# A change to a kernel

A Trainium2 kernel in Tile for eight cores. Each change is traced through the code before it is run; then its result is given, and at the end why.

## The reference

~~~python
import jax, jax.numpy as jnp
from jax import lax
import numpy as np
D_MODEL = 1024
BATCH = 1
SEQ = 256
DEPTH = 2
D_MIX = D_MODEL
CONV_CH = D_MIX // 2
SGU_CH = D_MIX - CONV_CH
CONV_GROUPS = 8
SGU_HEADS = 4
SGU_HEAD_DIM = SGU_CH // SGU_HEADS
CONV_WIDTH = 31
CHUNK = 128
D_IN = 2 * CONV_CH + 2 * SGU_CH
D_FF = 2816
N_EXPERTS = 8
TOP_K = 2
N_DENSE = (DEPTH + 1) // 2
N_MOE = DEPTH // 2
EPS = 1e-6
kernel_name = "hybrid_conv_gmlp_moe_block"
def rms_norm(x, g):
    xf = x.astype(jnp.float32)
    y = xf * lax.rsqrt(jnp.mean(xf * xf, axis=-1, keepdims=True) + EPS)
    return (y * g.astype(jnp.float32)).astype(x.dtype)
def group_layer_norm(x, n_groups, g, b):
    shp = x.shape
    xf = x.astype(jnp.float32).reshape(shp[:-1] + (n_groups, shp[-1] // n_groups))
    mu = jnp.mean(xf, axis=-1, keepdims=True)
    var = jnp.mean(jnp.square(xf - mu), axis=-1, keepdims=True)
    y = ((xf - mu) * lax.rsqrt(var + EPS)).reshape(shp)
    return (y * g.astype(jnp.float32) + b.astype(jnp.float32)).astype(x.dtype)
def causal_depthwise_conv(c, w, b):
    y = lax.conv_general_dilated(
        c, w, window_strides=(1,), padding=[(CONV_WIDTH - 1, 0)],
        dimension_numbers=('NWC', 'WIO', 'NWC'), feature_group_count=c.shape[-1])
    return y + b
def hybrid_mixer(h, w_in, conv_w, conv_b, conv_ng, conv_nb, sgu_ng, sgu_nb, sgu_w, sgu_b, w_out):
    B, S, _ = h.shape
    z = jnp.einsum('bsd,de->bse', h, w_in)
    a, gate, u, v = jnp.split(z, [CONV_CH, 2 * CONV_CH, 2 * CONV_CH + SGU_CH], axis=-1)
    c = a * jax.nn.sigmoid(gate)
    c = causal_depthwise_conv(c, conv_w, conv_b)
    c = jax.nn.silu(group_layer_norm(c, CONV_GROUPS, conv_ng, conv_nb))
    u = jax.nn.gelu(u, approximate=False)
    v = group_layer_norm(jax.nn.gelu(v, approximate=False), SGU_HEADS, sgu_ng, sgu_nb)
    n_chunks = S // CHUNK
    vc = v.reshape(B, n_chunks, CHUNK, SGU_HEADS, SGU_HEAD_DIM)
    mask = jnp.tril(jnp.ones((CHUNK, CHUNK), dtype=bool))
    ws = jnp.where(mask[None], sgu_w, jnp.zeros((), sgu_w.dtype))
    sp = jnp.einsum('hts,bnshd->bnthd', ws, vc) + jnp.transpose(sgu_b)[None, None, :, :, None]
    g_out = u * sp.reshape(B, S, SGU_CH)
    y = jnp.concatenate([c, g_out], axis=-1)
    return jnp.einsum('bse,ed->bsd', y, w_out)
def swiglu(h, wg, wu, wd):
    return jnp.einsum('...f,fd->...d', jax.nn.silu(h @ wg) * (h @ wu), wd)
def moe_swiglu(h, router, wg, wu, wd):
    B, S, D = h.shape
    ht = h.reshape(B * S, D)
    logits = jnp.einsum('td,de->te', ht, router).astype(jnp.float32)
    top_vals, top_idx = lax.top_k(logits, TOP_K)
    gates = jax.nn.softmax(top_vals, axis=-1)
    dense_gate = jnp.sum(jax.nn.one_hot(top_idx, N_EXPERTS, dtype=jnp.float32) * gates[..., None], axis=1)
    dense_gate = dense_gate.astype(h.dtype)
    out = jnp.zeros_like(ht)
    for e in range(N_EXPERTS):
        out = out + dense_gate[:, e:e + 1] * swiglu(ht, wg[e], wu[e], wd[e])
    return out.reshape(B, S, D)
def setup_float32(seed: int = 0) -> dict:
    key = jax.random.key(0)
    ks = jax.random.split(key, 24)
    nrm = lambda k, shp, s: jax.random.normal(k, shp, jnp.float32) * s
    L = DEPTH
    return {
        "x": nrm(ks[0], (BATCH, SEQ, D_MODEL), 1.0),
        "norm_mix": 1.0 + nrm(ks[1], (L, D_MODEL), 0.05),
        "w_in": nrm(ks[2], (L, D_MODEL, D_IN), D_MODEL ** -0.5),
        "conv_w": nrm(ks[3], (L, CONV_WIDTH, 1, CONV_CH), CONV_WIDTH ** -0.5),
        "conv_b": nrm(ks[4], (L, CONV_CH), 0.02),
        "conv_ng": 1.0 + nrm(ks[5], (L, CONV_CH), 0.05),
        "conv_nb": nrm(ks[6], (L, CONV_CH), 0.02),
        "sgu_ng": 1.0 + nrm(ks[7], (L, SGU_CH), 0.05),
        "sgu_nb": nrm(ks[8], (L, SGU_CH), 0.02),
        "sgu_w": nrm(ks[9], (L, SGU_HEADS, CHUNK, CHUNK), CHUNK ** -0.5),
        "sgu_b": 1.0 + nrm(ks[10], (L, SGU_HEADS, CHUNK), 0.1),
        "w_out": nrm(ks[11], (L, D_MIX, D_MODEL), D_MIX ** -0.5),
        "norm_ffn": 1.0 + nrm(ks[12], (L, D_MODEL), 0.05),
        "ffn_wg": nrm(ks[13], (N_DENSE, D_MODEL, D_FF), D_MODEL ** -0.5),
        "ffn_wu": nrm(ks[14], (N_DENSE, D_MODEL, D_FF), D_MODEL ** -0.5),
        "ffn_wd": nrm(ks[15], (N_DENSE, D_FF, D_MODEL), D_FF ** -0.5),
        "moe_router": nrm(ks[16], (N_MOE, D_MODEL, N_EXPERTS), D_MODEL ** -0.5),
        "moe_wg": nrm(ks[17], (N_MOE, N_EXPERTS, D_MODEL, D_FF), D_MODEL ** -0.5),
        "moe_wu": nrm(ks[18], (N_MOE, N_EXPERTS, D_MODEL, D_FF), D_MODEL ** -0.5),
        "moe_wd": nrm(ks[19], (N_MOE, N_EXPERTS, D_FF, D_MODEL), D_FF ** -0.5),
        "norm_final": 1.0 + nrm(ks[20], (D_MODEL,), 0.05),
    }
def reference_float32(x, norm_mix, w_in, conv_w, conv_b, conv_ng, conv_nb, sgu_ng, sgu_nb, sgu_w, sgu_b,
              w_out, norm_ffn, ffn_wg, ffn_wu, ffn_wd, moe_router, moe_wg, moe_wu, moe_wd, norm_final):
    for l in range(DEPTH):
        h = rms_norm(x, norm_mix[l])
        x = x + hybrid_mixer(h, w_in[l], conv_w[l], conv_b[l], conv_ng[l], conv_nb[l],
                             sgu_ng[l], sgu_nb[l], sgu_w[l], sgu_b[l], w_out[l])
        h = rms_norm(x, norm_ffn[l])
        i = l // 2
        if l % 2 == 0:
            x = x + swiglu(h, ffn_wg[i], ffn_wu[i], ffn_wd[i])
        else:
            x = x + moe_swiglu(h, moe_router[i], moe_wg[i], moe_wu[i], moe_wd[i])
    return rms_norm(x, norm_final)
_drawn_inputs = setup_float32
def setup_float32(seed=0):
    import zlib
    import numpy as np
    out = dict(_drawn_inputs(seed))
    spreads = {}
    factors = {'conv_nb': 3.632, 'sgu_nb': 3.929}
    for name, (base, spread) in spreads.items():
        noise = np.random.default_rng([zlib.crc32(name.encode()), seed]).standard_normal(out[name].shape)
        drawn = base * np.exp(spread * noise) if base else spread * noise
        out[name] = __import__('jax').numpy.asarray(drawn.astype(out[name].dtype))
    for name, factor in factors.items():
        out[name] = (out[name] * factor).astype(out[name].dtype)
    return out
def setup_inputs():
    return {k: jnp.asarray(v).astype(jnp.bfloat16) for k, v in setup_float32(0).items()}
def reference(**inputs):
    out = reference_float32(**{k: v.astype(jnp.float32) for k, v in inputs.items()})
    return jax.tree.map(lambda v: v.astype(jnp.bfloat16), out)
~~~

## The kernel

This version passes the check below. Parts that the changes do not touch are left out, as marked.

~~~python
import numpy as np
import concourse.bass as bass
from concourse import mybir
from concourse.masks import make_identity, make_upper_triangular
BF = mybir.dt.bfloat16
F32 = mybir.dt.float32
I32 = mybir.dt.int32
U32 = mybir.dt.uint32
AF = mybir.ActivationFunctionType
OP = mybir.AluOpType
G = [list(range(8))]
EPS = 1e-6
# ... lines 13 to 36 left out
def _body(tc, ins, outs):
    nc = tc.nc
    ET = mybir.EngineType
    sy, ac, ve, pe, gp = nc.sync, nc.scalar, nc.vector, nc.tensor, nc.gpsimd
    with tc.sbuf_pool(name="const", bufs=1) as cp, tc.sbuf_pool(name="wk", bufs=1) as wk, \
            tc.sbuf_pool(name="wt", bufs=1) as wt, tc.psum_pool(name="ps", bufs=4) as pp, tc.psum_pool(name="pg", bufs=1) as gpool:
        def ps(dt=F32):
            n = 512 if dt == F32 else 1024
            return pp.tile([128, n], dt, name="b")
        gbk = [gpool.tile([128, 512], F32, name=f"g{j}") for j in range(4)]
        gps = [gbk[j // 2][:, (j % 2) * 256:(j % 2) * 256 + 256] for j in range(8)]
        xin = wk.tile([128, 2, 1024], BF, name="xin", tag="A")
# ... lines 49 to 51 left out
        vpid = ve.partition_id()
        voff = (vpid % 2) * 64
# ... lines 54 to 56 left out
        def load_win(l, after=None, v=None):
# ... lines 58 to 62 left out
            for lo, col, m in parts if v is None else parts[3:] if v else parts[:3]:
                d = sy.dma_start(out=w[:, :, lo:lo + m], in_=src[:, :, bass.ds(col, m)])
# ... lines 65 to 67 left out
        def load_wou(l, after=None):
            wo = wt.tile([128, 1024], BF, name=f"wou{l}", tag="wou")
            wou.append(wo)
            d = sy.dma_start(out=wo[0:64, :], in_=ins["w_out"][l][bass.ds(pid * 64, 64), :])
            if after is not None:
                gate(d, after)
            sy.dma_start(out=wo[64:128, :], in_=ins["w_out"][l][bass.ds(pid * 64 + 512, 64), :])
# ... lines 75 to 81 left out
        epst = cp.tile([128, 1], F32, name="epst")
        ve.memset(epst[:], EPS)
        cwv = ins["conv_w"][:].rearrange("l j o c -> l j (o c)")
        pn = wk.tile([16, 128], BF, name="pn", tag="mcs")
        ac.dma_start(out=pn[:], in_=ins["norm_mix"][:].rearrange("l (k p) -> (l k) p", p=128))
        ac.activation(dmy[:, 0:1], dmy[:, 1:2], AF.Abs_reciprocal_sqrt)
        ac.dma_start(out=pv[32:63, 0:64], in_=cwv[0])
        ac.dma_start(out=pv[32:47, 64:128], in_=cwv[0, 16:31])
        ac.dma_start(out=pv[16:18, 0:64], in_=ins["conv_b"][:])
# ... lines 91 to 93 left out
        xow = [wk.tile([32, 512], BF, name=f"xow{x}", tag=f"pay{x}") for x in range(2)]
# ... lines 95 to 100 left out
        sy.dma_start(out=snb[:], in_=ins["sgu_nb"][:].rearrange("(o l) d -> o l d", o=1).broadcast_to([128, 2, 64]))
# ... lines 102 to 113 left out
        for x in range(2):
            sy.dma_start(out=xow[x][:], in_=ins["x"][0][bass.ds(pid * 32, 32), x * 512:(x + 1) * 512])
# ... lines 116 to 124 left out
        idn = cp.tile([128, 128], BF, name="idn")
        make_identity(nc, idn[:])
        one = cp.tile([128, 128], BF, name="one")
        gp.memset(one[:], 1.0)
        idf = cp.tile([128, 128], F32, name="idf")
        make_identity(nc, idf[:])
# ... lines 131 to 136 left out
        for h in range(2):
            gp.affine_select(out=cen[64 * h:64 * h + 64, :], in_=cen[64 * h:64 * h + 64, :], compare_op=OP.not_equal,
# ... lines 139 to 141 left out
        om = cp.tile([128, 128], BF, name="om")
        gp.memset(om[:], 1.0 / 1024)
        upi = cp.tile([128, 128], BF, name="upi")
        make_upper_triangular(nc, upi[:], 1.0, diag=True)
        ups = cp.tile([128, 128], BF, name="ups")
        make_upper_triangular(nc, ups[:], 1.0, diag=False)
# ... lines 148 to 151 left out
        cnti = cp.tile([1, 4], I32, name="cnti")
        def table(f):
            ac.activation(dmy[:, 0:1], dmy[:, 1:2], f)
        def warm(n, bank=0):
            for _ in range(n):
                pe.matmul(gps[bank].rearrange("p (a b) -> p a b", a=2), lhsT=idn[:],
                          rhs=idn[:].unsqueeze(1).broadcast_to([128, 2, 128]), start=True, stop=True)
        moe_q = []
        wgs, wus, wds = ins["moe_wg"][0], ins["moe_wu"][0], ins["moe_wd"][0]
        for e in range(2):
            hv = [(0, 704), (704, 1408)]
            order = [(k, h) for k in range(8) for h in hv] if e == 0 else [(k, h) for h in hv for k in range(8)]
            for k, (c0, c1) in order:
                moe_q.append((0.546, mwg[e][:, k, c0:c1], wgs[e][k * 128:(k + 1) * 128, c0:c1]))
                moe_q.append((0.546, mwu[e][:, k, c0:c1], wus[e][k * 128:(k + 1) * 128, c0:c1]))
# ... lines 167 to 169 left out
                    n = min(st, 11 - q)
                    moe_q.append((0.794 * n * (c[1] - c[0]) / 1024, (e, q, c), wds[e][q * 128:(q + n) * 128, c[0]:c[1]].rearrange("(k p) d -> p k d", p=128)))
        def feed(t, after=None):
            first = True
            while moe_q and t >= moe_q[0][0]:
                cost, dst, src = moe_q.pop(0)
                t -= cost
                if isinstance(dst, tuple):
                    e, q, c = dst
                    if e == 1 and q // 3 >= len(mwd[1]):
                        mwd[1].append(wt.tile([128, 3, 1024], BF, name=f"mwd1_{q // 3}", tag=("wg0", "wu0", "wd0", "mwd1_3")[q // 3]))
                    dst = mwd[e][q // 3][:, q % 3:q % 3 + src.shape[1], c[0]:c[1]]
                d = sy.dma_start(out=dst, in_=src)
                if after is not None and first:
                    gate(d, after)
                first = False
        def evac(i, out, in_):
# ... lines 187 to 198 stand in the diff
            tg = {"b": "ag0", "d": "ag1"}[name]
            al = [wk.tile([128, 8, 128], BF, name=f"ag{name}{x}", tag=f"{tg}{x}") for x in "AB"]
            with tc.collective(replica_groups=G, shared_outs=[r[:] for r in al], sems=2, stream=name) as cc:
                inc = []
                for x in range(2):
                    if kmajor:
                        dst = al[x][:].rearrange("p r f -> p (r f)").rearrange("p (k n) -> p k n", k=4)
                        inc.append(cc.remote_dma_broadcast_einops(dst, mine[x][:].rearrange("p (k t) -> p k t", t=32), remote_sem=cc.sems[x], repeat="R p k t -> S p k (R t)"))
                    else:
                        inc.append(cc.remote_dma_broadcast_einops(al[x][:], mine[x][:], remote_sem=cc.sems[x], repeat="R p f -> S p R f"))
# ... lines 209 to 247 stand in the diff
        def evac_bank(j, sv):
            last[0] = evac(j, sv[j // 2][:, 2 * (j % 2):2 * (j % 2) + 2], gbk[j][:].rearrange("p (i s t) -> p i s t", i=2, t=32))
        def mixer(l, hT, hC, R=None, r0=None):
            w = win[l]
            pg, pau = ps(), ps()
            pvs = [ps(), ps()]
            def mm_g(k):
                pe.matmul(pg[0:64, 0:256], lhsT=w[:, k, 128:192], rhs=hT(k), start=(k == 0), stop=(k == 7))
            def mm_au(k):
                pe.matmul(pau[:, 0:256], lhsT=w[:, k, 0:128], rhs=hT(k), start=(k == 0), stop=(k == 7))
            def mm_v(k, n):
                pe.matmul(pvs[n][:, 0:128], lhsT=hC(k, n), rhs=w[:, k, 192:320], start=(k == 0), stop=(k == 7))
            th = wk.tile([64, 256], F32, name=f"th{l}", tag="mA")
            vg = wk.tile([128, 2, 128], F32, name=f"vg{l}", tag="mB")
            if R is not None:
                for k in range(4):
                    mm_g(k)
                pR = R()
# ... lines 266 to 269 left out
                ve.tensor_tensor(out=pgR[:], in0=pg[0:64, 0:256], in1=Rb[0:64, :], op=OP.mult)
                ac.activation(th[:], pgR[:], AF.Tanh, scale=0.5)
# ... lines 272 to 275 left out
                for n in range(2):
                    for k in range(8):
                        mm_v(k, n)
                    ac.activation(vg[:, n, :], pvs[n][:, 0:128], AF.Gelu, scale=r0[:, n:n + 1])
            else:
# ... lines 281 to 286 left out
                ac.activation(th[:], pg[0:64, 0:256], AF.Tanh, scale=0.5)
                for k in range(4, 8):
                    mm_au(k)
                for n in range(2):
                    for k in range(8):
                        mm_v(k, n)
                    ac.activation(vg[:, n, :], pvs[n][:, 0:128], AF.Gelu)
            ug = wk.tile([128, 256], F32, name=f"ug{l}", tag="mC")
            if R is not None:
                th2 = wk.tile([64, 256], F32, name="th2", tag="mD")
                ve.scalar_tensor_tensor(out=th2[:], in0=th[:], scalar=1.0, in1=Rb[0:64, :], op0=OP.add, op1=OP.mult)
                for t0, t1 in ((0, 136), (136, 256)):
                    ve.tensor_tensor(out=cpad[0:64, 30 + t0:30 + t1], in0=th2[:, t0:t1], in1=pau[0:64, t0:t1], op=OP.mult)
                    ve.tensor_tensor(out=cpad[64:128, 14 + t0:14 + t1], in0=th2[:, t0:t1], in1=pau[0:64, t0:t1], op=OP.mult)
                ve.tensor_tensor(out=ug[64:128, :], in0=pau[64:128, 0:256], in1=Rb[64:128, :], op=OP.mult)
                ac.activation(ug[64:128, :], ug[64:128, :], AF.Gelu)
                wst0()
                bc0()
            else:
                for t0, t1 in ((0, 136), (136, 256)):
                    ve.scalar_tensor_tensor(out=cpad[0:64, 30 + t0:30 + t1], in0=th[:, t0:t1], scalar=1.0, in1=pau[0:64, t0:t1], op0=OP.add, op1=OP.mult)
                    ve.scalar_tensor_tensor(out=cpad[64:128, 14 + t0:14 + t1], in0=th[:, t0:t1], scalar=1.0, in1=pau[0:64, t0:t1], op0=OP.add, op1=OP.mult)
                ac.activation(ug[64:128, :], pau[64:128, 0:256], AF.Gelu)
            table(AF.Abs_reciprocal_sqrt)
            pc = ps()
# ... lines 312 to 322 left out
            ac.activation(rv[:], mv[:, :, 1], AF.Abs_reciprocal_sqrt, bias=epst[:])
            sq = wk.tile([64, 256], BF, name=f"csq{l}", tag="mcs")
            ac.activation(sq[:], pc[0:64, 0:256], AF.Square, bias=bc[l][:])
            for n in range(2):
                ve.tensor_scalar(out=vh[:, n, :], in0=vg[:, n, bass.ds(voff, 64)], scalar1=mv[:, n, 0:1], scalar2=rv[:, n:n + 1], op0=OP.subtract, op1=OP.mult)
            if R is not None:
                post_conv()
            psp = ps()
            yT = wk.tile([128, 256], BF, name=f"yT{l}", tag="myT")
            pvv = ps()
            pe.matmul(pvv[0:64, 0:256], lhsT=o64[:], rhs=sq[:], start=True, stop=True)
            for n in range(2):
                pe.matmul(psp[64:128, n * 128:(n + 1) * 128], lhsT=vh[:, n, :], rhs=wsT[l][:], start=True, stop=True)
            warm((12, 13)[l])
            rc = wk.tile([64, 256], F32, name=f"rc{l}", tag="mA")
            ac.activation(rc[:], pvv[0:64, 0:256], AF.Abs_reciprocal_sqrt, bias=epst[0:64, :])
            t2 = wk.tile([128, 2, 128], F32, name=f"t2{l}", tag="mB")
            ve.scalar_tensor_tensor(out=t2[64:128], in0=psp[64:128, 0:256].rearrange("p (n t) -> p n t", n=2),
                                    scalar=par2[64:128, 24 + l:25 + l], in1=Bt[l][64:128, :].unsqueeze(1).broadcast_to([64, 2, 128]),
                                    op0=OP.mult, op1=OP.add)
            ve.tensor_tensor(out=yT[64:128, :], in0=t2[64:128].rearrange("p n t -> p (n t)"), in1=ug[64:128, :], op=OP.mult)
            tt = wk.tile([64, 256], F32, name=f"tt{l}", tag="mD")
            ve.scalar_tensor_tensor(out=tt[:], in0=pc[0:64, 0:256], scalar=bc[l][:], in1=rc[:], op0=OP.add, op1=OP.mult)
            ac.activation(yT[0:64, :], tt[:], AF.Silu, bias=par2[0:64, 26 + l:27 + l], scale=par2[0:64, 24 + l:25 + l])
            send, sv = send_tile(f"m{l}")
            for j in range(4):
                for i in range(2):
                    pe.matmul(bank(j, i), lhsT=wou[l][:, (2 * j + i) * 128:(2 * j + i + 1) * 128], rhs=yT[:], start=True, stop=True)
                evac_bank(j, sv)
            table(AF.Abs_reciprocal_sqrt)
            return send
        warm(4)
        ssq = wk.tile([128, 2], F32, name="ssq")
        junk = wk.tile([128, 2, 1024], BF, name="junk", tag="B")
        for c in range(2):
            ac.activation(junk[:, c, :], xin[:, c, :], AF.Square, accum_out=ssq[:, c:c + 1])
        r0 = wk.tile([128, 2], F32, name="r0")
        ac.activation(r0[:], ssq[:], AF.Abs_reciprocal_sqrt, bias=epst[:], scale=1.0 / 1024)
        table(AF.Gelu)
        par = cp.tile([128, 64], F32, name="par")
        par2 = cp.tile([128, 64], F32, name="par2")
        gffn = [par2[:, 0:8], par2[:, 8:16]]
        gfin = par2[:, 16:24]
        hT0 = wk.tile([128, 8, 256], BF, name="hT0", tag="C")
        parn = cp.tile([128, 16], F32, name="parn")
        gmix = [parn[:, 0:8], parn[:, 8:16]]
        ppn = gps[6].bitcast(BF)
        pe.transpose(ppn[:, 0:16], pn[:], idn[0:16, 0:16])
        ve.tensor_copy(parn[:], ppn[:, 0:16])
        for c in range(2):
            for x in range(2):
                p = ps(BF)
                for k in range(4):
                    pe.transpose(p[:, k * 128:(k + 1) * 128], xin[:, c, (4 * x + k) * 128:(4 * x + k + 1) * 128], idn[:])
                ve.tensor_tensor(out=hT0[:, 4 * x:4 * x + 4, c * 128:(c + 1) * 128], in0=p[:, 0:512].rearrange("p (k t) -> p k t", k=4),
                                 in1=gmix[0][:, 4 * x:4 * x + 4].unsqueeze(2).broadcast_to([128, 4, 128]), op=OP.mult)
        ppv = gps[2].bitcast(BF)
        pe.transpose(ppv[:, 0:64], pv[:], idn[0:64, 0:64])
        dg = wk.tile([128, 2, 128], F32, name="dg", tag="nxg")
        for n in range(2):
            ve.tensor_scalar(out=dg[:, n, :], in0=idn[:], scalar1=r0[:, n:n + 1], scalar2=None, op0=OP.mult)
        ve.tensor_copy(par[:], ppv[:, 0:64])
        warm(4)
# ... lines 386 to 389 left out
        def build_cw(l):
            eng = gp
            eng.tensor_tensor(out=cw[l][:], in0=cen[:].unsqueeze(1).broadcast_to([128, 16, 64]),
                              in1=(par, par2)[l][:, 32:48].unsqueeze(2).broadcast_to([128, 16, 64]), op=OP.mult)
# ... lines 394 to 396 left out
        def consts0(l):
# ... lines 398 to 400 left out
            return lambda: ve.tensor_tensor(out=bc[l][:], in0=par[0:64, 16 + l:17 + l], in1=pb[0:64, 0:1], op=OP.subtract)
        def consts1(l):
            pt = gps[2].bitcast(BF)
            pe.transpose(pt[:, 0:128], sgw[:, l, :], idn[:])
            return lambda: ve.tensor_tensor(out=wsT[l][:], in0=pt[:, 0:128], in1=upi[:], op=OP.mult)
        def consts2(l):
            pB = gps[3]
            pe.matmul(pB[64:128, 0:128], lhsT=snb[:, l, :], rhs=wsT[l][:], start=True, stop=False)
            pe.matmul(pB[64:128, 0:128], lhsT=one[0:1, 0:64], rhs=sgb[0:1, l, :], start=False, stop=True)
# ... lines 410 to 417 left out
        def post_conv():
            consts2(0)
            ppw = gps[6].bitcast(BF)
            pe.transpose(ppw[:, 0:64], pw[:], idn[0:64, 0:64])
            ve.tensor_copy(par2[:], ppw[:, 0:64])
        feed(1.1)
        send = mixer(0, lambda k: hT0[:, k, :], lambda k, n: hT0[:, k, n * 128:(n + 1) * 128], R=bcast_r, r0=r0)
        recv = a2a(send, "a")
        pxo = ps(BF)
        for k in range(8):
            pe.transpose(pxo[:, k * 32:(k + 1) * 32], xow[k // 4][:, (k % 4) * 128:(k % 4) * 128 + 128], idn[0:32, 0:32])
        xT = wk.tile([128, 256], F32, name="xT0", tag="xn0")
        ve.tensor_copy(xT[:], pxo[:, 0:256])
        rtf = cp.tile([128, 8, 8], F32, name="rtf")
        prt = gps[4].bitcast(BF)
        for e in range(8):
            pe.transpose(prt[:, e * 8:(e + 1) * 8], rtr[:, :, e], idn[0:8, 0:8])
        ve.tensor_copy(rtf[:], prt[:, 0:64].rearrange("p (e k) -> p k e", e=8))
        pr = residual(xT)
# ... lines 437 to 443 stand in the diff
        a1 = [t[:].rearrange("p s (k t) -> p k s t", t=32) for t in ag1]
        load_win(1, last[0], True)
        load_wou(1)
        feed(7.7)
        bc1 = consts0(1)
        wst1 = consts1(1)
        bc1()
        wst1()
        warm(8)
        act = wk.tile([128, 3, 256], BF, name="act0", tag="C")
        kk = [128, 128, 96]
        def gu(f, pq, k0, k1):
            m = kk[f]
            for u, wsrc in enumerate((wg0, wu0)):
                for k in range(k0, k1):
                    pe.matmul(pq[u][0:m, 0:256], lhsT=wsrc[:, k, f * 128:f * 128 + m], rhs=a1[k // 4][:, k % 4], start=(k == 0), stop=(k == 7))
        def glu(f, pq):
            m = kk[f]
            sg = wk.tile([128, 256], F32, name=f"sg{f}", tag=f"sgm{f}")
            ac.activation(sg[0:m, :], pq[0][0:m, 0:256], AF.Silu)
            ve.tensor_tensor(out=act[0:m, f, :], in0=sg[0:m, :], in1=pq[1][0:m, 0:256], op=OP.mult)
        pq = [[ps(), ps()], [ps(), ps()], [gbk[2], gbk[3]]]
# ... lines 466 to 473 left out
        send, sv = send_tile("f")
        fl = ps()
# ... lines 476 to 479 left out
            for q in range(2):
                down(j, 0, q)
        for j in range(4):
            for q in range(2 if j < 2 else 0, 3):
                down(j, 0, q)
            if j == 3:
                ac.copy(sv[1][:, 2], bank(3, 0).rearrange("p (s t) -> p s t", t=32))
            for q in range(3):
                down(j, 1, q)
            if j == 3:
                last[0] = ac.copy(sv[1][:, 3], fl[:, 0:256].rearrange("p (s t) -> p s t", t=32))
            if j < 3:
                evac_bank(j, sv)
        table(AF.Abs_reciprocal_sqrt)
        recv = a2a(send, "c")
        feed(2.8, last[0])
# ... lines 496 to 502 stand in the diff
        feed(10.7, last[0])
        consts2(1)
        warm(12)
        a2v = [t[:].rearrange("p r f -> p (r f)").rearrange("p (k n) -> p k n", k=4) for t in a2]
        send = mixer(1, lambda k: a2v[k // 4][:, k % 4], lambda k, n: a2v[k // 4][:, k % 4, n * 128:(n + 1) * 128])
        recv = a2a(send, "e")
# ... lines 509 to 574 stand in the diff
        def load_shapes(i, engines):
            for eng, et in engines:
                _, v = nc.values_load_multi_w_load_instructions(cnt[0:1, i:i + 2], engines=(et,), min_val=1, max_val=256,
                                                                skip_runtime_bounds_check_because="a count of 0/1 flags over 256 tokens, clamped from below when written")
                eng.move_shape([eng.shape_register(i), eng.shape_register(i + 1)], [[(1, v[0])], [(1, v[1])]])
                if i == 2 and eng is pe:
                    eng.move_shape([eng.shape_register(6), eng.shape_register(7)], [[(1, (v[0] + 1) // 2)], [(1, (v[1] + 1) // 2)]])
                    for e in range(2):
                        nE[(eng, "t2", e)] = eng.shape_register(6 + e)
                for e in range(2):
                    nE[(eng, e) if i == 0 else (eng, "b2", e)] = eng.shape_register(i + e)
        def build_p(e):
            for c in range(2):
                ve.tensor_scalar(out=P[:, c, e, :], in0=iot[:], scalar1=po[:, 2 * c + e:2 * c + e + 1], scalar2=mf[:, c, e:e + 1], op0=OP.is_equal, op1=OP.mult)
        build_p(0)
        load_shapes(0, ((pe, ET.PE), (ac, ET.Activation), (ve, ET.DVE)))
        hse = [wk.tile([128, 8, 256], BF, name="hs0", tag="A"), wk.tile([128, 8, 256], BF, name="hs1", tag="B")]
# ... lines 592 to 599 left out
        def dyn_copy(i, e, out, in_):
            if i % 2 == 0:
                ve.tensor_copy(out.shape_from_register(nE[(ve, e)]), in_.shape_from_register(nE[(ve, e)]))
            else:
                ac.activation(out.shape_from_register(nE[(ac, e)]), in_.shape_from_register(nE[(ac, e)]), AF.Copy)
        def gather(e):
            r = nE[(pe, e)]
            for j in range(4):
                p = ps()
                for i in range(2):
                    k = 2 * j + i
                    for c in range(2):
                        pe.matmul(p[:, i * 256:(i + 1) * 256].shape_from_register(r), lhsT=hall[k // 4][:, c, (k % 4) * 128:(k % 4) * 128 + 128],
                                  rhs=P[:, c, e, :].shape_from_register(r), start=(c == 0), stop=(c == 1))
                for i in range(2):
                    dyn_copy(i, e, hse[e][:, 2 * j + i, :], p[:, i * 256:(i + 1) * 256])
        aTs = [wk.tile([128, 11, 256], BF, name=f"aT{e}", tag="C" if e == 0 else "Cx") for e in range(1)]
        def gate_up(e, f, aT):
            r = nE[(pe, e)]
            p = [gps[2 * (f % 4)], gps[2 * (f % 4) + 1]]
            for u, wsrc in enumerate((mwg[e], mwu[e])):
                for k in range(8):
                    pe.matmul(p[u].shape_from_register(r), lhsT=wsrc[:, k, f * 128:(f + 1) * 128],
                              rhs=hse[e][:, k, :].shape_from_register(r), start=(k == 0), stop=(k == 7))
            sg = sgt[f % 3]
            ac.activation(sg[:].shape_from_register(nE[(ac, e)]), p[0].shape_from_register(nE[(ac, e)]), AF.Silu)
# ... lines 626 to 631 stand in the diff
        def build_g():
            for e in range(2):
                p = ps(BF)
                for b in range(2):
                    for c in range(2):
                        pe.transpose(p[:, b * 256 + c * 128:b * 256 + c * 128 + 128], PG[:, c, e, b * 128:(b + 1) * 128], idn[:])
                for b in range(2):
                    evac(b, Gm[:, e, b, :].rearrange("p (q c) -> p c q", c=2), p[:, b * 256:(b + 1) * 256].rearrange("p (c q) -> p c q", c=2))
        def down_j(e, aT, yd, j, split=None):
            r = nE[(pe, e)]
            for i in range(2):
                k = 2 * j + i
                o = split[i] if split else bank(j, i)
                for f in range(11):
                    pe.matmul(o.shape_from_register(r), lhsT=mwd[e][f // 3][:, f % 3, k * 128:(k + 1) * 128],
                              rhs=aT[:, f, :].shape_from_register(r), start=(f == 0), stop=(f == 10))
                if split:
                    evac(i + 1, yd[:, k, :], o)
            if not split:
                evac(j, yd[:, 2 * j:2 * j + 2, :], gbk[j][:].rearrange("p (i t) -> p i t", i=2))
        def slotmajor(e, j, yd):
            for b in range(2):
                p = ps(BF)
                for i in range(2):
                    o, w = p[:, i * 128:(i + 1) * 128], idn[:]
# ... lines 657 to 662 left out
                else:
                    r = nE[(ac, "b2", e)]
                    ac.activation(o.shape_from_register(r), q.shape_from_register(r), AF.Copy)
        def comb(e, b, o, k, first, last):
# ... lines 667 to 670 left out
            pe.matmul(o, lhsT=ys[e][b][:, k * 128:(k + 1) * 128], rhs=q, start=first, stop=last)
        def comb_k(o, k):
            comb(0, 0, o, k, True, False)
            comb(0, 1, o, k, False, False)
            comb(1, 0, o, k, False, False)
            comb(1, 1, o, k, False, True)
# ... lines 677 to 679 left out
        ve.tensor_scalar(out=n2[:], in0=po[0:1, 4:6], scalar1=128.5, scalar2=255.0, op0=OP.is_gt, op1=OP.mult)
        ve.tensor_scalar(out=cnt[0:1, 2:4], in0=n2[:], scalar1=1.0, scalar2=None, op0=OP.add)
        aT = aTs[0]
        for f in range(11):
            gate_up(0, f, aT)
            if f == 1:
                build_pg()
            if f == 6:
                build_g()
        gather(1)
        yd0 = wk.tile([128, 8, 256], BF, name="yd0", tag="A")
        for j in range(4):
            down_j(0, aT, yd0, j)
        load_shapes(2, ((pe, ET.PE), (ac, ET.Activation)))
        aT = wk.tile([128, 11, 256], BF, name="aT1", tag="C")
        for f in range(11):
            gate_up(1, f, aT)
            if 1 <= f <= 4:
# ... lines 698 to 710 stand in the diff
                      rhs=aT[:, f, :].shape_from_register(r1), start=start, stop=(f == 10))
        oA = [gbk[0], gbk[1], gbk[2], gbk[3], pz[0], pz[1]]
        o3 = pz[2:4]
        def down_3(f0, f1):
            for f in range(f0, f1):
                for i in range(2):
                    down_f(f, 6 + i, o3[i][:, 0:256], f == 0)
        def slot_j(j, bk):
            p = bk[:].bitcast(BF)
            for b in range(2):
                for i in range(2):
                    o, w = p[:, b * 256 + i * 128:b * 256 + (i + 1) * 128], idn[:]
                    if b == 1:
                        o, w = (t.shape_from_register(nE[(pe, "t2", 1)]) for t in (o, w))
                    pe.matmul(o, lhsT=yd1[:, 2 * j + i, b * 128:(b + 1) * 128], rhs=w, is_transpose=True, start=True, stop=True)
            ve.tensor_copy(ys[1][0][:, j * 256:(j + 1) * 256], p[:, 0:256])
            r = nE[(ac, "b2", 1)]
            ac.activation(ys[1][1][:, j * 256:(j + 1) * 256].shape_from_register(r), p[:, 256:512].shape_from_register(r), AF.Copy)
        for f in range(11):
            for k in range(6):
                down_f(f, k, oA[k][:, 0:256], f == 0)
        for k in range(6):
            dyn_copy(k, 1, yd1[:, k, :], oA[k][:, 0:256])
        down_3(0, 6)
        slot_j(0, gbk[0])
        slot_j(1, gbk[1])
# ... lines 737 to 763 stand in the diff
                cc.wait_inc(cc.sems[x], inc[x], acquire=[fall[x][:]])
        for x in range(2):
            (sy, ac)[x].dma_start(out=outs[0][0].rearrange("(q c) d -> q c d", c=2)[:, :, x * 512:(x + 1) * 512], in_=fall[x][:])
~~~

## The check

Each version is built for the chip and then run in the instruction-level simulator with its race detector on. The run must end, and the outputs must be finite and agree with the reference within bounds. A version can fail by a data race, a semaphore race, a deadlock, NaN or inf, wrong values, a read of memory that it has not written, or a refusal by the build. The simulator fills memory that was never written with NaN and refuses most reads of bytes that still belong to an earlier tile. Tile gives a tile its slot at its first write; tiles of one tag take their slots in the order in which the code first writes them, while other ready work may be reordered; a deadlock over slots is found when the kernel is built. The race detector takes semaphore waits and drains, with what follows from them, as order. Queue order serves between TensorE's matmuls and transposes, except in the row-tile case below; on another engine it does not order a compute instruction's write after an earlier compute instruction's read, whatever the distance. It also counts as data races, when nothing orders them, two engines on one PSUM bank and 32-partition quadrant, reads included; two matmuls from different row tiles of one tiling mode into one bank and quadrant; and two Pool instructions in which different Q7 cores both read or both write the same 16 partitions, the cores being counted from each operand's start partition. A wait on an engine's compute instruction covers its earlier compute instructions. Most reads of SBUF or PSUM bytes last written under another tensor's name are refused, padding included.

## Change 1, to the kernel above

~~~diff
--- before.py
+++ after.py
@@ -187,12 +187,15 @@
             if i % 2 == 0:
                 return ve.tensor_copy(out, in_)
             return ac.copy(out, in_)
-        def a2a(send, name, K=4):
+        HALF = ((0, 4), (4, 8))
+        THIRD = ((0, 4), (4, 6), (6, 8))
+        def a2a(send, name, cuts=HALF):
             tg = {"a": "recv0", "c": "recv1", "e": "recv0", "z": "recv1"}[name]
-            recv = [wk.tile([128, 8, 32 * m], BF, name=f"recv{name}{x}", tag=f"{tg}{x}") for x, m in (("A", K), ("B", 8 - K))]
-            with tc.collective(replica_groups=G, shared_outs=[r[:] for r in recv], sems=2, stream=name) as cc:
-                inc = [cc.remote_dma_broadcast_einops(recv[x][:], send[x][:], remote_sem=cc.sems[x], rearrange="R p S f -> S p R f") for x in range(2)]
-                for x in range(2):
+            recv = [wk.tile([128, 8, 32 * (k1 - k0)], BF, name=f"recv{name}{x}", tag=f"{tg}{x}") for x, (k0, k1) in zip("ABC", cuts)]
+            n = len(cuts)
+            with tc.collective(replica_groups=G, shared_outs=[r[:] for r in recv], sems=n, stream=name) as cc:
+                inc = [cc.remote_dma_broadcast_einops(recv[x][:], send[x][:], remote_sem=cc.sems[x], rearrange="R p S f -> S p R f") for x in range(n)]
+                for x in range(n):
                     cc.wait_inc(cc.sems[x], inc[x], acquire=[recv[x][:]])
             return recv
         def allgather(mine, name, kmajor=False):
@@ -209,39 +212,51 @@
                 for x in range(2):
                     cc.wait_inc(cc.sems[x], inc[x], acquire=[al[x][:]])
             return al
-        def residual(xold, K=4):
+        def residual(xold):
             p = [ps(), ps()]
-            for x, (k0, k1) in enumerate(((0, K), (K, 8))):
-                pe.matmul(p[x][:, 0:32 * (k1 - k0)], lhsT=idf[:], rhs=xold[:, 32 * k0:32 * k1], start=True, stop=False)
+            for x in range(2):
+                pe.matmul(p[x][:, 0:128], lhsT=idf[:], rhs=xold[:, x * 128:(x + 1) * 128], start=True, stop=False)
             return p
-        def sum_norm(recv, p, g, name, want, K=4):
+        def add_parts(recv, p, g, name, cuts=HALF, dt=F32):
             sq = wk.tile([128, 256], BF, name="sq" + name, tag="nsq")
-            xg = wk.tile([128, 8, 32], F32, name="xg" + name, tag="nxg")
-            pm = ps()
-            for x, (k0, k1) in enumerate(((0, K), (K, 8))):
-                px = p[x][:, 0:32 * (k1 - k0)]
+            xg = wk.tile([128, 8, 32], dt, name="xg" + name, tag="nxg")
+            for (k0, k1), r in zip(cuts, recv):
+                x, c0 = k0 // 4, 32 * (k0 % 4)
                 for s in range(8):
-                    pe.matmul(px, lhsT=idn[:], rhs=recv[x][:, s, :], start=False, stop=(s == 7))
-                ac.activation(sq[:, 32 * k0:32 * k1], px, AF.Square)
-                ve.tensor_tensor(out=xg[:, k0:k1, :], in0=px.rearrange("p (k t) -> p k t", t=32),
-                                 in1=g[:, k0:k1].unsqueeze(2).broadcast_to([128, k1 - k0, 32]), op=OP.mult)
-            for k in range(8):
-                pe.matmul(pm[:, 0:32], lhsT=om[:], rhs=sq[:, k * 32:(k + 1) * 32], start=(k == 0), stop=(k == 7))
-            rs = wk.tile([128, 32], F32, name="rs" + name, tag="nrs")
-            ac.activation(rs[:], pm[:, 0:32], AF.Abs_reciprocal_sqrt, bias=epst[:])
-            h = [wk.tile([128, 128], want, name=f"h{name}{x}", tag=f"nh{x}") for x in range(2)]
-            for x in range(2):
-                last[0] = ve.tensor_tensor(out=h[x][:].rearrange("p (k t) -> p k t", t=32), in0=xg[:, 4 * x:4 * x + 4, :],
-                                           in1=rs[:].unsqueeze(1).broadcast_to([128, 4, 32]), op=OP.mult)
+                    pe.matmul(p[x][:, c0:c0 + 32 * (k1 - k0)], lhsT=idn[:], rhs=r[:, s, :], start=False, stop=(s == 7 and k1 % 4 == 0))
+                if k1 % 4 == 0:
+                    ac.activation(sq[:, x * 128:(x + 1) * 128], p[x][:, 0:128], AF.Square)
+                    ve.tensor_tensor(out=xg[:, 4 * x:4 * x + 4, :], in0=p[x][:, 0:128].rearrange("p (k t) -> p k t", t=32),
+                                     in1=g[:, 4 * x:4 * x + 4].unsqueeze(2).broadcast_to([128, 4, 32]), op=OP.mult)
+            return sq, xg
+        def saver(p, name):
             def save():
                 xn = wk.tile([128, 256], F32, name="x" + name, tag="xn" + str(int(name) % 2))
                 for x in range(2):
                     ve.tensor_copy(xn[:, x * 128:(x + 1) * 128], p[x][:, 0:128])
                 return xn
-            return save, h
+            return save
+        def sum_norm(recv, p, g, name):
+            pm = ps()
+            sq, xg = add_parts(recv, p, g, name)
+            for k in range(8):
+                pe.matmul(pm[:, 0:32], lhsT=om[:], rhs=sq[:, k * 32:(k + 1) * 32], start=(k == 0), stop=(k == 7))
+            rs = wk.tile([128, 32], F32, name="rs" + name, tag="nrs")
+            ac.activation(rs[:], pm[:, 0:32], AF.Abs_reciprocal_sqrt, bias=epst[:])
+            h = [wk.tile([128, 128], BF, name=f"h{name}{x}", tag=f"nh{x}") for x in range(2)]
+            for x in range(2):
+                last[0] = ve.tensor_tensor(out=h[x][:].rearrange("p (k t) -> p k t", t=32), in0=xg[:, 4 * x:4 * x + 4, :],
+                                           in1=rs[:].unsqueeze(1).broadcast_to([128, 4, 32]), op=OP.mult)
+            return saver(p, name), h
+        def rstd_tok(sq, pm, name):
+            for k in range(8):
+                pe.matmul(pm[0:32, 0:1], lhsT=sq[:, k * 32:(k + 1) * 32], rhs=om[:, 0:1], start=(k == 0), stop=(k == 7))
+            rs = wk.tile([32, 1], F32, name="rt" + name, tag="nrs")
+            ac.activation(rs[:], pm[0:32, 0:1], AF.Abs_reciprocal_sqrt, bias=epst[0:32, :])
+            return rs
         last = [None]
-        def send_tile(name, K=4):
-            send = [wk.tile([128, 8, 32 * m], BF, name=f"send{name}{x}", tag=f"send{x}" if m <= 4 else "A") for x, m in enumerate((K, 8 - K))]
+        def send_tile(name, cuts=HALF):
+            send = [wk.tile([128, 8, 32 * (k1 - k0)], BF, name=f"send{name}{x}", tag=f"send{x}") for x, (k0, k1) in enumerate(cuts)]
             return send, [t[:].rearrange("p s (k t) -> p k s t", t=32) for t in send]
         def bank(j, i):
             return gps[2 * j + i]
@@ -437,7 +452,7 @@
         warm(2)
         load_win(1, last[0], False)
         feed(1.1)
-        sv1, h1 = sum_norm(recv, pr, gffn[0], "1", BF)
+        sv1, h1 = sum_norm(recv, pr, gffn[0], "1")
         table(AF.Silu)
         x1 = sv1()
         ag1 = allgather(h1, "b")
@@ -496,7 +511,7 @@
         build_cw(1)
         pr = residual(x1)
         warm(8)
-        sv2, h2 = sum_norm(recv, pr, gmix[1], "2", BF)
+        sv2, h2 = sum_norm(recv, pr, gmix[1], "2")
         table(AF.Gelu)
         x2 = sv2()
         a2 = allgather(h2, "d", True)
@@ -509,66 +524,70 @@
         feed(4.9, last[0])
         pr = residual(x2)
         warm(10)
-        sv3, h3 = sum_norm(recv, pr, gffn[1], "3", F32)
-        table(AF.Silu)
+        pm = ps()
+        sq, xg = add_parts(recv, pr, gffn[1], "3")
+        sv3 = saver(pr, "3")
         h3b = wk.tile([128, 256], BF, name="h3b")
         for x in range(2):
-            ve.tensor_copy(h3b[:, x * 128:(x + 1) * 128], h3[x][:])
-        pl = ps()
+            ve.tensor_copy(h3b[:, x * 128:(x + 1) * 128].rearrange("p (k t) -> p k t", t=32), xg[:, 4 * x:4 * x + 4, :])
+        rs3 = rstd_tok(sq, pm, "3")
+        pl = gbk[1]
         for k in range(8):
-            pe.matmul(pl[0:32, 0:8], lhsT=h3[k // 4][:, (k % 4) * 32:(k % 4) * 32 + 32], rhs=rtf[:, k, :], start=(k == 0), stop=(k == 7))
-        pth = [ps(BF), ps(BF)]
+            pe.matmul(pl[0:32, 0:8], lhsT=xg[:, k, :], rhs=rtf[:, k, :], start=(k == 0), stop=(k == 7))
+        pth = [gbk[2][:].bitcast(BF), gbk[3][:].bitcast(BF)]
         for k in range(8):
             pe.transpose(pth[k // 4][0:32, (k % 4) * 128:(k % 4 + 1) * 128], h3b[:, k * 32:(k + 1) * 32], idn[:])
         pay = [wk.tile([32, 512], BF, name=f"pay{x}", tag=f"pay{x}") for x in range(2)]
+        for x in range(2):
+            ac.activation(pay[x][:], pth[x][0:32, 0:512], AF.Copy, scale=rs3[:])
+        table(AF.Silu)
         lg = wk.tile([32, 8], F32, name="lg")
-        ve.tensor_copy(lg[:], pl[0:32, 0:8])
+        ve.tensor_scalar(out=lg[:], in0=pl[0:32, 0:8], scalar1=rs3[:], scalar2=None, op0=OP.mult)
         m8 = wk.tile([32, 8], F32, name="m8")
         ve.max(m8[:], lg[:])
-        dl = wk.tile([32, 4], F32, name="dl")
-        ve.tensor_tensor(out=dl[:, 0:1], in0=m8[:, 1:2], in1=m8[:, 0:1], op=OP.subtract)
-        ac.copy(pay[0][:], pth[0][0:32, 0:512])
-        ac.activation(dl[:, 1:2], dl[:, 0:1], AF.Tanh, scale=0.5)
-        ac.copy(pay[1][:], pth[1][0:32, 0:512])
         i8 = wk.tile([32, 8], U32, name="i8")
         ve.max_index(i8[:], m8[:], lg[:])
+        dl = wk.tile([32, 1], F32, name="dl")
+        ve.tensor_tensor(out=dl[:], in0=m8[:, 0:1], in1=m8[:, 1:2], op=OP.subtract)
         oh = wk.tile([32, 2, 8], F32, name="oh")
         ve.tensor_tensor(out=oh[:], in0=io8[:].unsqueeze(1).broadcast_to([32, 2, 8]), in1=i8[:, 0:2].unsqueeze(2).broadcast_to([32, 2, 8]), op=OP.is_equal)
-        oa = wk.tile([32, 2, 8], F32, name="oa")
-        ve.tensor_tensor(out=oa[:, 0, :], in0=oh[:, 1, :], in1=oh[:, 0, :], op=OP.subtract)
-        ve.tensor_tensor(out=oa[:, 1, :], in0=oh[:, 1, :], in1=oh[:, 0, :], op=OP.add)
         gd = wk.tile([32, 8], BF, name="gd")
-        ig = ve.scalar_tensor_tensor(out=gd[:], in0=oa[:, 0, :], scalar=dl[:, 1:2], in1=oa[:, 1, :], op0=OP.mult, op1=OP.add)
+        sd = wk.tile([32, 8], F32, name="sd")
+        oa = wk.tile([32, 8], F32, name="oa")
+        ig = ve.tensor_tensor(out=gd[:], in0=oh[:, 0, :], in1=oh[:, 1, :], op=OP.add)
+        ve.tensor_tensor(out=oa[:], in0=oh[:, 0, :], in1=oh[:, 1, :], op=OP.subtract)
+        ve.tensor_scalar(out=sd[:], in0=oa[:], scalar1=dl[:], scalar2=None, op0=OP.mult)
         x3 = sv3()
         hall = [wk.tile([128, 2, 512], BF, name=f"hall{x}", tag=f"ag1{x}") for x in "AB"]
         gall = wk.tile([128, 2, 8], BF, name="gall")
-        with tc.collective(replica_groups=G, shared_outs=[hall[0][:], hall[1][:], gall[:]], sems=3, stream="h") as cc:
+        sall = wk.tile([128, 2, 8], F32, name="sall")
+        with tc.collective(replica_groups=G, shared_outs=[hall[0][:], hall[1][:], gall[:], sall[:]], sems=4, stream="h") as cc:
             pat = dict(repeat="R (p c) f -> S (R p) c f", sizes={"c": 2})
-            inc = [cc.remote_dma_broadcast_einops(hall[0][:], pay[0][:], remote_sem=cc.sems[0], **pat),
-                   cc.remote_dma_broadcast_einops(gall[:], gd[:], remote_sem=cc.sems[1], **pat),
-                   cc.remote_dma_broadcast_einops(hall[1][:], pay[1][:], remote_sem=cc.sems[2], **pat)]
-            for x, t in enumerate((hall[0], gall, hall[1])):
+            inc = [cc.remote_dma_broadcast_einops(gall[:], gd[:], remote_sem=cc.sems[0], **pat),
+                   cc.remote_dma_broadcast_einops(hall[0][:], pay[0][:], remote_sem=cc.sems[1], **pat),
+                   cc.remote_dma_broadcast_einops(hall[1][:], pay[1][:], remote_sem=cc.sems[2], **pat),
+                   cc.remote_dma_broadcast_einops(sall[:], sd[:], remote_sem=cc.sems[3], **pat)]
+            for x, t in enumerate((gall, hall[0], hall[1], sall)):
                 cc.wait_inc(cc.sems[x], inc[x], acquire=[t[:]])
         feed(100, ig)
-        warm(14)
-        gsl = gall[:, :, bass.ds((vpid // 2) * 2, 2)]
-        mb = wk.tile([128, 2, 2], BF, name="mb")
-        ve.tensor_scalar(out=mb[:], in0=gsl, scalar1=0.0, scalar2=None, op0=OP.is_gt)
+        warm(10)
+        off = (vpid // 2) * 2
+        pk = ps()
+        pkv = pk[:, 0:24].rearrange("p (j e) -> p j e", e=8)
+        m0, m1 = gall[:, 0, :], gall[:, 1, :]
+        pe.matmul(pkv[:, 2], lhsT=one[:], rhs=m0, start=True, stop=False)
+        pe.matmul(pkv[:, 2], lhsT=one[:], rhs=m1, start=False, stop=True)
+        pe.matmul(pkv[:, 0], lhsT=ups[:], rhs=m0, start=True, stop=True)
+        pe.matmul(pkv[:, 1], lhsT=ups[:], rhs=m1, start=True, stop=False)
+        pe.matmul(pkv[:, 1], lhsT=one[:], rhs=m0, start=False, stop=True)
+        warm(5)
         mf = wk.tile([128, 2, 2], F32, name="mf")
-        ve.tensor_scalar(out=mf[:], in0=gsl, scalar1=0.0, scalar2=None, op0=OP.is_gt)
+        ve.tensor_copy(mf[:], gall[:, :, bass.ds(off, 2)])
+        cnt = wk.tile([1, 4], I32, name="cnt")
+        ve.tensor_scalar(out=cnt[0:1, 0:2], in0=pkv[0:1, 2, bass.ds(off, 2)], scalar1=64.0, scalar2=None, op0=OP.max)
+        po = wk.tile([128, 6], F32, name="po")
+        ve.tensor_copy(po[:].rearrange("p (j e) -> p j e", e=2), pkv[:, :, bass.ds(off, 2)])
         gt = wk.tile([128, 2, 2], F32, name="gt")
-        ve.tensor_copy(gt[:], gsl)
-        pk = ps()
-        pe.matmul(pk[:, 4:6], lhsT=one[:], rhs=mb[:, 0, :], start=True, stop=False)
-        pe.matmul(pk[:, 4:6], lhsT=one[:], rhs=mb[:, 1, :], start=False, stop=True)
-        pe.matmul(pk[:, 0:2], lhsT=ups[:], rhs=mb[:, 0, :], start=True, stop=True)
-        pe.matmul(pk[:, 2:4], lhsT=ups[:], rhs=mb[:, 1, :], start=True, stop=False)
-        pe.matmul(pk[:, 2:4], lhsT=one[:], rhs=mb[:, 0, :], start=False, stop=True)
-        warm(5)
-        cnt = wk.tile([1, 4], I32, name="cnt")
-        ve.tensor_scalar(out=cnt[0:1, 0:2], in0=pk[0:1, 4:6], scalar1=64.0, scalar2=None, op0=OP.max)
-        po = wk.tile([128, 6], F32, name="po")
-        ve.tensor_copy(po[:], pk[:, 0:6])
         P = wk.tile([128, 2, 2, 256], BF, name="P", tag="send0")
         PG = wk.tile([128, 2, 2, 256], BF, name="PG", tag="send1")
         nE = {}
@@ -626,6 +645,10 @@
             ve.tensor_tensor(out=aT[:, f, :], in0=sg[:], in1=p[1], op=OP.mult)
         Gm = wk.tile([128, 2, 2, 256], BF, name="Gm")
         def build_pg():
+            sdl = wk.tile([128, 2, 2], F32, name="sdl")
+            ve.tensor_copy(sdl[:], sall[:, :, bass.ds(off, 2)])
+            ac.activation(sdl[:], sdl[:], AF.Tanh, scale=0.5)
+            ve.scalar_tensor_tensor(out=gt[:], in0=sdl[:], scalar=1.0, in1=mf[:], op0=OP.add, op1=OP.mult)
             for e in range(2):
                 for c in range(2):
                     ve.tensor_scalar(out=PG[:, c, e, :], in0=P[:, c, e, :], scalar1=gt[:, c, e:e + 1], scalar2=0.5, op0=OP.mult, op1=OP.mult)
@@ -698,13 +721,16 @@
                 slotmajor(0, f - 1, yd0)
             if f == 5:
                 pz = [ps() for _ in range(4)]
-        send, sv = send_tile("z", 6)
+        send, sv = send_tile("z", THIRD)
         yd1 = wk.tile([128, 8, 256], BF, name="yd1", tag="B")
         gp.memset(yd1[:], 0.0)
         def comb_j(j, eng, bk):
             for i in range(2):
                 comb_k(bk[:, i * 256:(i + 1) * 256], 2 * j + i)
             last[0] = evac(eng, sv[0][:, 2 * j:2 * j + 2], bk[:].rearrange("p (i s t) -> p i s t", i=2, t=32))
+        def comb_1(k, bk):
+            comb_k(bk[:, 0:256], k)
+            last[0] = evac(k, sv[k // 2 - 1][:, k % 2], bk[:, 0:256].rearrange("p (s t) -> p s t", t=32))
         r1 = nE[(pe, 1)]
         def down_f(f, k, o, start):
             pe.matmul(o.shape_from_register(r1), lhsT=mwd[1][f // 3][:, f % 3, k * 128:(k + 1) * 128],
@@ -737,27 +763,32 @@
         slot_j(2, gbk[2])
         down_3(6, 9)
         comb_j(0, 0, pz[0])
-        comb_j(1, 1, pz[1])
         down_3(9, 11)
         for i in range(2):
-            dyn_copy(i + 1, 1, yd1[:, 6 + i, :], o3[i][:, 0:256])
-        comb_j(2, 1, gbk[0])
+            dyn_copy(1, 1, yd1[:, 6 + i, :], o3[i][:, 0:256])
+        comb_j(1, 1, pz[1])
         slot_j(3, gbk[3])
-        for i in range(2):
-            comb_k(gbk[1 + i][:, 0:256], 6 + i)
-            evac(i, sv[1][:, i], gbk[1 + i][:, 0:256].rearrange("p (s t) -> p s t", t=32))
+        comb_1(4, gbk[0])
+        comb_1(5, gbk[1])
+        comb_1(6, gbk[2])
+        comb_1(7, pz[0])
         table(AF.Abs_reciprocal_sqrt)
-        recv = a2a(send, "z", 6)
-        pr = residual(x3, 6)
+        recv = a2a(send, "z", THIRD)
+        pr = residual(x3)
         warm(3)
-        x4, h4 = sum_norm(recv, pr, gfin, "4", BF, 6)
+        pm = ps()
+        sq, xg = add_parts(recv, pr, gfin, "4", THIRD, BF)
+        rs4 = rstd_tok(sq, pm, "4")
         fin = [wk.tile([32, 512], BF, name=f"fin{x}", tag=f"pay{x}") for x in range(2)]
         fall = [wk.tile([128, 2, 512], BF, name=f"fall{x}", tag=f"ag0{x}") for x in "AB"]
         for x in range(2):
-            pth = ps(BF)
+            pth = gbk[2 + x][:].bitcast(BF)
             for k in range(4):
-                pe.transpose(pth[0:32, k * 128:(k + 1) * 128], h4[x][:, k * 32:(k + 1) * 32], idn[:])
-            evac(x, fin[x][:], pth[0:32, 0:512])
+                pe.transpose(pth[0:32, k * 128:(k + 1) * 128], xg[:, 4 * x + k, :], idn[:])
+            if x == 0:
+                ac.activation(fin[x][:], pth[0:32, 0:512], AF.Copy, scale=rs4[:])
+            else:
+                ve.tensor_scalar(out=fin[x][:], in0=pth[0:32, 0:512], scalar1=rs4[:], scalar2=None, op0=OP.mult)
         with tc.collective(replica_groups=G, shared_outs=[t[:] for t in fall], sems=2, stream="y") as cc:
             inc = [cc.remote_dma_broadcast_einops(fall[x][:], fin[x][:], remote_sem=cc.sems[x], repeat="R (p c) f -> S (R p) c f", sizes={"c": 2}) for x in range(2)]
             for x in range(2):
~~~

### Trace

1. Hunks in order.
 - a2a takes `cuts`. It makes up to three recv tiles (tags `…A/B/C`) and n semaphores.
 - `residual` loses K. `add_parts`, `saver`, `rstd_tok` are new, and `sum_norm` is rebuilt on `add_parts` and `saver`.
 - `send_tile` takes cuts, with tags send0..2.
 - Router phase: the norm factor is applied per token after transposes, and `pl` and `pth` move to gbk[1..3]. `gd` becomes a 0/1 mask, `sd` is a signed logit gap, `sall` is new, and there are four semaphores.
 - Positions: counts cover all 8 experts in `pk[:, 0:24]`, and the slice at `off` comes afterwards.
 - `build_pg` makes `gt` with Tanh.
 - Tail: send z in three parts, `comb_1`, new PSUM bank assignment, final scaling by `rs4`.

2. PSUM accumulation in `add_parts`. `residual` writes `p[x][:, 0:128]` with start=True, stop=False.
 - HALF: (0,4) gives x=0, c0=0, width 128; (4,8) gives x=1, c0=0, width 128.
 - THIRD: (0,4) as before; (4,6) gives x=1, c0=0, cols 0:64; (6,8) gives x=1, c0=32*2=64, cols 64:128.
 - All eight s-matmuls of each part use start=False onto columns whose bits the residual matmul set, so they add.
 - No second start lands in those banks in between: `warm` is on gbk[0], and `pm` is its own bank.

3. Can cols 0:64 of p[1] be read before completion, given that their last matmul has stop=False? For (4,6), `k1 % 4` is 2, so no read is issued. The reads come after (6,8), behind both parts in the code, and Tile orders readers after the writes. Per the Trainium skill's PSUM page, on hardware `last_mm` has no observable effect and a synchronised mid-group read is allowed. The values are complete.

4. Recv and send shapes. For THIRD, send tiles are [128,8,128], [128,8,64], [128,8,64], and the recv tiles match. The rearranged views have 4, 2 and 2 k-slots.
 - `comb_j(0)` fills sv[0][:,0:2], `comb_j(1)` fills sv[0][:,2:4].
 - `comb_1(4)`: `sv[k // 2 - 1][:, k % 2]` = sv[1][:,0]; 5 gives sv[1][:,1]; 6 gives sv[2][:,0]; 7 gives sv[2][:,1].
 - Every byte is written before `a2a(send, "z", THIRD)`.

5. Tags. send0 was held by P (2·2·256·2 = 2048 B), and sendz0 is also 2048 B. P's printed later reads are `gather(1)` and `build_pg`, both before `comb_j(0)`. PG (send1) is last read by `build_g` at f=6. recv1A/B came from stream "c", long consumed. send2 and recv1C are new tags of 1024 B each. recv1A shrinks from 3072 to 2048, and nh0/nh1 go from 512 to 256 each. With `sall`, `sd` and `sdl`, net growth is under 1 KiB; the total cannot be formed from the printed lines.

6. Norm algebra. `rstd_tok`: out[t,0] = Σ_k Σ_p sq[p, k*32+t]·(1/1024), the per-token mean square on partitions 0..31. `rs` is [32,1], bias `epst[0:32, :]`. The logits use xg = x·g in fp32 with `rtf` in fp32, then `scalar1=rs3[:]`. That equals (x·g·rstd)·router. The payload is bf16(xg) transposed, then scaled by rs3: one extra bf16 rounding on that path only. Routing itself stays fp32.

7. Gates. dl = m0−m1 ≥ 0. oa = oh0−oh1, so sd = +d at the best expert and −d at the second. `build_pg`: tanh(0.5·sd)+1, times mf, then times 0.5 in PG gives sigmoid(±d), the two-way softmax. Unselected experts have tanh(0)+1 = 1 but mf = 0, and P is already zero there. Correct. `gd` holds exactly 0 or 1 in bf16.

8. Counting. gall[:,c,:] is [128,8]. `pkv[:,2]` (cols 16:24) starts, then adds. `pkv[:,0]` (0:8) starts alone. `pkv[:,1]` (8:16) starts, then adds. Each start clears the bank's bits, yet no group is open across another's start, and data of finished groups stays. `po` as (j e), e=2 gives cols 0:2 chunk 0, 2:4 chunk 1, 4:6 counts, which fits `po[:, 2 * c + e]` and `po[0:1, 4:6]`. off = (vpid//2)*2 is at most 6, so 6:8 stays inside 8. The PSUM reads at the register offset are 4-byte elements on VectorE, so element aligned.

9. PSUM banks in the router phase. `ps` has four slots: pr0, pr1, pm, pk. The next `ps()` (gather's) needs a free slot, and `x3 = sv3()`, printed earlier, is the last reader of pr0 and pr1. No slot cycle. gbk[1] is written by TensorE then read by VectorE; gbk[2] and gbk[3] are read by ScalarE. Tile serialises same-bank accesses of two engines.

10. Does `gbk[2][:].bitcast(BF)` read another tensor's bytes? The transposes write [0:32, 0:512] through the same tile, and the readers take exactly [0:32, 0:512]. Closed by that extent.

11. Collective "h": `sall` [128,2,8] F32 receives `sd` [32,8] under `(p c)` with c=2, like gall. Each of the four semaphores has its own broadcast and wait: the tuple `(gall, hall[0], hall[1], sall)` matches the inc order. `sall` is acquired before `build_pg` reads it.

12. `build_pg` chain: VectorE copies into sdl, ScalarE applies Tanh in place, VectorE forms gt. These cross-engine dependencies are on one tracked tile. `gt` has its first write here, and its printed readers follow in the same function. Whether the left-out lines between read gt is not visible; its only printed consumer is PG.

13. Tail order. After `down_3(9,11)`, both `dyn_copy(1, 1, …)` run on ScalarE with nE[(ac,1)], loaded by `load_shapes(0, …)`. slot_j(3) then reads yd1 k=6,7.
 - `comb_1(4, gbk[0])` and `comb_1(5, gbk[1])` need ys from slot_j(2).
 - `comb_1(6, gbk[2])` and `comb_1(7, pz[0])` need slot_j(3).
 - All four precede in program order. pz[0] was evacuated in `comb_j(0, 0, pz[0])`, and its rewrite starts with start=True after that read.
 - The residual for "4" reuses pz slots once these readers finish; none of them waits on it. No deadlock.

14. Final scaling. xg is bf16 in tag nxg, transposed with bf16 `idn` into a bf16 view: dtypes match. `ac.activation(…, AF.Copy, scale=rs4[:])` uses a [32,1] pointer scale, which ScalarE takes per partition; VectorE's `tensor_scalar` takes an fp32 pointer scalar. Extra rounding is one bf16 step before the output rounding. The unused x4 save is gone with no reader left.

15. Weighing. No certain fault appears. The riskiest new accesses are the split accumulation in p[1], closed by `k1 % 4 == 0` guarding the reads, and the Copy with pointer scale, where a builder rule could object. Remaining doubt is that rule, the unseen space total and the added rounding. The forecast is that the version passes.

Verdict before the run: it passes the check (chance of passing: 82 in 100).

### Result

The version passed the check.

## Why change 1 passed

A near version produced NaN or inf:

~~~text
concourse.bass_interp.WorkerFailure: Worker process crashed during simulation: 3 (exit code 1), 7 (exit code 1)
Worker 3 raised bass_rust.NonfiniteError: gd_999 has 2 nan elements, 0.26041666666666663%
(The other workers' errors are in this exception's `raised`, and on stderr.)
~~~

From that version to this one (the hunks that bear on the fault; 3 others are left out):

~~~diff
--- before.py
+++ after.py
@@ -552,18 +552,21 @@
         oh = wk.tile([32, 2, 8], F32, name="oh")
         ve.tensor_tensor(out=oh[:], in0=io8[:].unsqueeze(1).broadcast_to([32, 2, 8]), in1=i8[:, 0:2].unsqueeze(2).broadcast_to([32, 2, 8]), op=OP.is_equal)
-        gd = wk.tile([32, 24], BF, name="gd")
+        gd = wk.tile([32, 8], BF, name="gd")
+        sd = wk.tile([32, 8], F32, name="sd")
         oa = wk.tile([32, 8], F32, name="oa")
+        ig = ve.tensor_tensor(out=gd[:], in0=oh[:, 0, :], in1=oh[:, 1, :], op=OP.add)
         ve.tensor_tensor(out=oa[:], in0=oh[:, 0, :], in1=oh[:, 1, :], op=OP.subtract)
-        ve.tensor_tensor(out=gd[:, 0:8], in0=oh[:, 0, :], in1=oh[:, 1, :], op=OP.add)
-        ig = ve.tensor_scalar(out=gd[:, 8:24].bitcast(F32), in0=oa[:], scalar1=dl[:], scalar2=None, op0=OP.mult)
+        ve.tensor_scalar(out=sd[:], in0=oa[:], scalar1=dl[:], scalar2=None, op0=OP.mult)
         x3 = sv3()
         hall = [wk.tile([128, 2, 512], BF, name=f"hall{x}", tag=f"ag1{x}") for x in "AB"]
-        gall = wk.tile([128, 2, 24], BF, name="gall")
-        with tc.collective(replica_groups=G, shared_outs=[hall[0][:], hall[1][:], gall[:]], sems=3, stream="h") as cc:
+        gall = wk.tile([128, 2, 8], BF, name="gall")
+        sall = wk.tile([128, 2, 8], F32, name="sall")
+        with tc.collective(replica_groups=G, shared_outs=[hall[0][:], hall[1][:], gall[:], sall[:]], sems=4, stream="h") as cc:
             pat = dict(repeat="R (p c) f -> S (R p) c f", sizes={"c": 2})
             inc = [cc.remote_dma_broadcast_einops(gall[:], gd[:], remote_sem=cc.sems[0], **pat),
                    cc.remote_dma_broadcast_einops(hall[0][:], pay[0][:], remote_sem=cc.sems[1], **pat),
-                   cc.remote_dma_broadcast_einops(hall[1][:], pay[1][:], remote_sem=cc.sems[2], **pat)]
-            for x, t in enumerate((gall, hall[0], hall[1])):
+                   cc.remote_dma_broadcast_einops(hall[1][:], pay[1][:], remote_sem=cc.sems[2], **pat),
+                   cc.remote_dma_broadcast_einops(sall[:], sd[:], remote_sem=cc.sems[3], **pat)]
+            for x, t in enumerate((gall, hall[0], hall[1], sall)):
                 cc.wait_inc(cc.sems[x], inc[x], acquire=[t[:]])
         feed(100, ig)
~~~

The place that could break is the payload that carries the routing data. `gd` is now `[32, 8]` BF, written only by `oh[:, 0, :]` plus `oh[:, 1, :]`, so every element is 0 or 1. The logit gap goes in its own F32 tile: `sd`, sent to `sall`.

The near version packed both into one BF tile, writing `gd[:, 8:24].bitcast(F32)`. Read as bf16, the low half of an fp32 word may have all exponent bits set and a nonzero mantissa, which is a NaN pattern although the fp32 value is finite. The message fits: `gd_999 has 2 nan elements`, and 2/768 = 0.2604 %, where 768 = 32·24 is exactly that tile. The instruction is not named; the printed read that fits is the broadcast, which reads `gd[:]` as BF. The write goes through an F32 view, and the check runs on operands that are read.

The message's percentage counts 768 bf16 elements, which fits the deciding rule: nonfinite values are judged in the dtype of the view through which an operand is read, and `gd[:]` is read without a bitcast, so as BF. A plain DMA copy moves bytes, so on a chip the packed form would probably have been harmless (not run).

The other risky place, the split accumulation in `p[1]`, stays right because only the residual matmul starts that bank and `k1 % 4 == 0` holds back its readers.

The trace in hindsight. Step 7 decided it: "`gd` holds exactly 0 or 1 in bf16", with step 11 noting that `sall` is F32 and receives `sd`; recounted, the two match in dtype and, over eight cores, in size (8·32·8 = 128·2·8 elements). Neither step named packing fp32 bits into a bf16 tile as the danger. Steps 2 to 4 recount correctly: 64 + 64 columns in `p[1]`, and all eight k-slots filled.

The pass settles the doubts of step 15: the pointer `scale=rs4[:]` on Copy builds, the space suffices, and the added rounding stays within bounds. Steps 5 and 12 leaned partly on left-out lines, and step 5 formed no total.

To carry over. When a change packs data for a transfer, check that every view through which the data is read gives finite values in that view's dtype: fp32 bits bitcast into a bf16 tile can be NaN to the simulator's check when they are read through a bf16 view, while finite values in a separate fp32 tile, read as fp32, are not.
